# A change to a kernel

A Trainium2 kernel in Tile. Each change is traced through the code before it is run; then its result is given, and at the end why.

## The inputs

From the reference program:

~~~python
D_MODEL = 1024
BATCH = 1
SEQ = 512
DEPTH = 2
N_A_LAYERS = max(1, DEPTH // 2)
N_B_LAYERS = DEPTH - N_A_LAYERS
SSM_GROUP = 16
SSM_GROUPS = D_MODEL // SSM_GROUP
SSM_STATE = 64
STEP_MIN = 1e-3
STEP_MAX = 1e-1
N_HEADS = 16
QK_NOPE_DIM = 64
QK_ROPE_DIM = 32
QK_DIM = QK_NOPE_DIM + QK_ROPE_DIM
V_DIM = 64
Q_LORA_RANK = 384
KV_LORA_RANK = 256
ROPE_THETA = 10000.0
Q_BLOCK = 128
D_FF = -(-8 * D_MODEL // (3 * 256)) * 256
EPS = 1e-6
NEG_INF = -1e30
kernel_name = 'yoco_s5_mla_hybrid'
~~~

The reference program's inputs, by name, type and shape:

~~~text
x: float32 [1, 512, 1024]
positions: int32 [1, 512]
mix_norm: float32 [2, 1024]
ffn_norm: float32 [2, 1024]
ffn_w_gate_up: float32 [2, 1024, 5632]
ffn_w_down: float32 [2, 2816, 1024]
ssm_w_in: float32 [1, 1024, 1024]
ssm_lambda_re: float32 [1, 64, 64]
ssm_lambda_im: float32 [1, 64, 64]
ssm_log_step: float32 [1, 64]
ssm_b_re: float32 [1, 64, 64, 16]
ssm_b_im: float32 [1, 64, 64, 16]
ssm_c_re: float32 [1, 64, 16, 64]
ssm_c_im: float32 [1, 64, 16, 64]
ssm_d: float32 [1, 1024]
ssm_w_glu: float32 [1, 1024, 2048]
kv_in_norm: float32 [1024]
mla_w_kv_a: float32 [1024, 288]
mla_kv_a_norm: float32 [256]
mla_w_kv_b: float32 [256, 2048]
mla_k_nope_norm: float32 [64]
mla_k_rope_norm: float32 [32]
mla_w_q_a: float32 [1, 1024, 384]
mla_q_a_norm: float32 [1, 384]
mla_w_q_b: float32 [1, 384, 1536]
mla_q_nope_norm: float32 [1, 64]
mla_q_rope_norm: float32 [1, 32]
mla_w_o: float32 [1, 1024, 1024]
~~~

## The kernel

This version passes the check below. Parts that the changes do not touch are left out, as marked.

~~~python
from contextlib import ExitStack
import numpy as np
import concourse.bass as bass
from concourse import mybir
F32 = mybir.dt.float32
F32R = mybir.dt.float32r
BF16 = mybir.dt.bfloat16
I32 = mybir.dt.int32
AF = mybir.ActivationFunctionType
ALU = mybir.AluOpType
AX = mybir.AxisListType
PSUM = bass.MemoryType.PSUM
P = 128
D = 1024
S = 512
KD = D // P
DFF = 2816
KF = DFF // P
T = 4
C = S // T
NPAIR = 32
NCT = 8
PPC = NPAIR // NCT
H = 16
RQ = 384
RKV = 256
EPS = 1e-6
MAGIC = 12582912.0
LOG2E = 1.4426950408889634
PI = float(np.float32(np.pi))
def _round12(v):
    m, e = np.frexp(np.float64(v))
    return float(np.ldexp(np.round(m * 4096.0) / 4096.0, e))
INV1 = _round12(1.0 / (2.0 * np.pi))
INV2 = _round12(1.0 / (2.0 * np.pi) - INV1)
INV3 = float(np.float32(1.0 / (2.0 * np.pi) - INV1 - INV2))
LN2H = _round12(np.log(2.0))
LN2L = float(np.float32(np.log(2.0) - LN2H))
TWO_PI_DOWN = float(np.nextafter(np.float32(2.0 * np.pi), np.float32(0.0)))
TWO_PI_SAFE = TWO_PI_DOWN * (1.0 - 2.0 ** -22)
def const_table():
    p = np.arange(P)
    cols = {}
    cols["ident"] = np.eye(P)
    cols["kvec"] = np.broadcast_to(np.concatenate([np.arange(16), 16 * np.arange(8)]), (P, 24))
    cols["rep"] = np.zeros((P, T, P))
    for i in range(T):
        for r in range(32):
            cols["rep"][r, i, i * 32 + r] = 1.0
    cols["rep"] = cols["rep"].reshape(P, T * P)
    cols["g2mask"] = np.stack([((p // 16) % 2) == g2 for g2 in range(2)], axis=1)
    cols["kdelta"] = (p[:, None] % 16) == np.arange(16)[None, :]
    cols["causal"] = np.where(np.arange(P)[None, :] <= p[:, None], 0.0, -1e30)
    inv = np.float32(10000.0) ** (-np.arange(0, 32, 2, dtype=np.float32) / np.float32(32))
    cols["invfreq"] = np.broadcast_to(inv, (P, 16))
    cols["ones"] = np.ones((P, P))
    off, at, parts = {}, 0, []
    for n, a in cols.items():
        off[n] = (at, at + a.shape[1])
        at += a.shape[1]
        parts.append(np.asarray(a, np.float32))
    return np.concatenate(parts, axis=1), off
_CONST, _COFF = const_table()
TCARGS = {"schedule_with_timeline_sim": True}
class Trunk:
    def __init__(self, ctx, tc, a):
        self.ctx, self.tc, self.nc, self.a = ctx, tc, tc.nc, a
        nc = self.nc
        self.const = ctx.enter_context(tc.tile_pool(name="const", bufs=1))
        self.wp = ctx.enter_context(tc.tile_pool(name="wp", bufs=1))
        self.ct = self.const.tile([P, _CONST.shape[1]], F32, name="ctab")
        self.sm = self.const.tile([P, a["smalls"].shape[1]], F32, name="smalls")
        self.x = self.const.tile([P, KD, S], F32, name="x")
        self.hp = ctx.enter_context(tc.tile_pool(name="hp", bufs=1))
        self.eps = self.const.tile([P, 1], F32, name="eps")
        nc.vector.memset(self.eps, EPS)
        self.halfpi = self.const.tile([P, 1], F32, name="halfpi")
        nc.vector.memset(self.halfpi, float(np.pi / 2))
    def c(self, n):
        lo, hi = _COFF[n]
        return self.ct[:, lo:hi]
    def s(self, n):
        lo, hi = self.soff[n]
        return self.sm[:, lo:hi]
    def banks(self, st, **tags):
        self.psp = st.enter_context(self.tc.tile_pool(name="psp", bufs=1, space=PSUM))
        self.nb = tags
    def ps(self, tag="ps"):
        return self.psp.tile([P, 512], F32, name="ps_" + tag, tag=tag, bufs=self.nb[tag])
    def weights(self, src, shape, gain=None):
        nc = self.nc
        cols = int(np.prod(shape))
        w = self.wp.tile([P, 1024], F32, name="w", bufs=2)[:, :cols]
        wh = self.wp.tile([P, 1024], F32R, name="wh", bufs=3)[:, :cols]
        wl = self.wp.tile([P, 1024], F32R, name="wl", bufs=3)[:, :cols]
        nc.sync.dma_start(out=w, in_=src)
        if gain is not None:
            m = cols // gain.shape[1]
            wv = w.rearrange("p (k m) -> p k m", m=m)
            nc.gpsimd.tensor_tensor(out=wv, in0=wv, in1=gain.unsqueeze(2).broadcast_to([P, gain.shape[1], m]), op=ALU.mult)
        nc.scalar.activation(out=wh, in_=w, func=AF.Copy)
        nc.vector.tensor_tensor(out=wl, in0=w, in1=wh.bitcast(F32), op=ALU.subtract)
        if len(shape) > 1:
            names = "abcd"[:len(shape)]
            pat = f"p ({' '.join(names)}) -> p {' '.join(names)}"
            kw = {n: d for n, d in zip(names, shape)}
            wh, wl = wh.rearrange(pat, **kw), wl.rearrange(pat, **kw)
        return wh, wl
    def mm3(self, out, lhs, rhs, start, stop):
        nc = self.nc
        (lh, ll), (rh, rl) = lhs, rhs
        nc.tensor.matmul(out=out, lhsT=lh, rhs=rh, start=start, stop=False)
        nc.tensor.matmul(out=out, lhsT=lh, rhs=rl, start=False, stop=False)
        nc.tensor.matmul(out=out, lhsT=ll, rhs=rh, start=False, stop=stop)
    def products(self, outs, ws, hs, split=False):
        n = len(hs)
        for ks in ((range(n - 1), range(n - 1, n)) if split else (range(n),)):
            for out, w in zip(outs, ws):
                for k in ks:
                    self.mm3(out, (w[0][:, k], w[1][:, k]), hs[k], k == 0, k == n - 1)
    def split(self, hi, lo, src, gain=None):
        nc = self.nc
        if gain is None:
            nc.scalar.activation(out=hi, in_=src, func=AF.Copy)
            nc.vector.tensor_tensor(out=lo, in0=src, in1=hi.bitcast(F32), op=ALU.subtract)
        else:
            nc.scalar.activation(out=hi, in_=src, func=AF.Copy, scale=gain)
            nc.vector.scalar_tensor_tensor(out=lo, in0=src, scalar=gain, in1=hi.bitcast(F32), op0=ALU.mult, op1=ALU.subtract)
    def rsqrt(self, pool, out, src, scale, tag):
        v = self.nc.vector
        shp = list(out.shape)
        x = pool.tile(shp, F32, name=tag + "x")
        t = pool.tile(shp, F32, name=tag + "t")
        y = pool.tile(shp, I32, name=tag + "y")
        v.tensor_scalar(out=x, in0=src, scalar1=scale, scalar2=EPS, op0=ALU.mult, op1=ALU.add)
        v.tensor_scalar(out=y, in0=x.bitcast(I32), scalar1=-0.5, scalar2=1597463007.0, op0=ALU.mult, op1=ALU.add)
        y = y.bitcast(F32)
        for k in range(3):
            v.tensor_tensor(out=t, in0=y, in1=x, op=ALU.mult)
            v.scalar_tensor_tensor(out=t, in0=t, scalar=-0.5, in1=y, op0=ALU.mult, op1=ALU.mult)
            v.scalar_tensor_tensor(out=out if k == 2 else y, in0=t, scalar=1.5, in1=y, op0=ALU.add, op1=ALU.mult)
    def round_off(self, out, src, scale=1.0):
        v = self.nc.vector
        v.tensor_scalar(out=out, in0=src, scalar1=scale, scalar2=MAGIC, op0=ALU.mult, op1=ALU.add)
        v.tensor_scalar(out=out, in0=out, scalar1=-MAGIC, scalar2=None, op0=ALU.add)
    def exp_exact(self, pool, out, src, tag):
        v = self.nc.vector
        shp = list(out.shape)
        x = pool.tile(shp, F32, name=tag + "x")
        n = pool.tile(shp, F32, name=tag + "n")
        r = pool.tile(shp, F32, name=tag + "r")
        q = pool.tile(shp, F32, name=tag + "q")
        e = pool.tile(shp, I32, name=tag + "e")
        v.tensor_scalar(out=x, in0=src, scalar1=-87.0, scalar2=88.0, op0=ALU.max, op1=ALU.min)
        self.round_off(n, x, LOG2E)
        v.scalar_tensor_tensor(out=r, in0=n, scalar=-LN2H, in1=x, op0=ALU.mult, op1=ALU.add)
        v.scalar_tensor_tensor(out=r, in0=n, scalar=-LN2L, in1=r, op0=ALU.mult, op1=ALU.add)
        cs = [1.0 / 5040, 1.0 / 720, 1.0 / 120, 1.0 / 24, 1.0 / 6, 0.5, 1.0]
        v.tensor_scalar(out=q, in0=r, scalar1=cs[0], scalar2=None, op0=ALU.mult)
        for cc in cs[1:]:
            v.scalar_tensor_tensor(out=q, in0=q, scalar=cc, in1=r, op0=ALU.add, op1=ALU.mult)
        v.tensor_scalar(out=e, in0=n, scalar1=127.0, scalar2=8388608.0, op0=ALU.add, op1=ALU.mult)
        v.scalar_tensor_tensor(out=out, in0=q, scalar=1.0, in1=e.bitcast(F32), op0=ALU.add, op1=ALU.mult)
    def turns(self, pool, x, tag):
        v = self.nc.vector
        shp = list(x.shape)
        xh = pool.tile(shp, F32R, name=tag + "xh")
        xl = pool.tile(shp, F32, name=tag + "xl")
        f = pool.tile(shp, F32, name=tag + "f")
        n = pool.tile(shp, F32, name=tag + "n")
        s = pool.tile(shp, F32, name=tag + "s")
        v.tensor_copy(out=xh, in_=x)
        xf = xh.bitcast(F32)
        v.tensor_tensor(out=xl, in0=x, in1=xf, op=ALU.subtract)
        v.tensor_scalar(out=f, in0=xf, scalar1=INV1, scalar2=None, op0=ALU.mult)
        self.round_off(n, f)
        v.tensor_tensor(out=f, in0=f, in1=n, op=ALU.subtract)
        v.tensor_scalar(out=s, in0=xl, scalar1=INV2, scalar2=None, op0=ALU.mult)
        for y, k in ((xf, INV3), (xl, INV1), (xf, INV2)):
            v.scalar_tensor_tensor(out=s, in0=y, scalar=k, in1=s, op0=ALU.mult, op1=ALU.add)
        p = pool.tile(shp, F32, name=tag + "p")
        v.tensor_tensor(out=p, in0=f, in1=s, op=ALU.add)
        self.round_off(n, p)
        v.tensor_tensor(out=p, in0=f, in1=n, op=ALU.subtract)
        v.tensor_tensor(out=p, in0=p, in1=s, op=ALU.add)
        return f, s, p
    def sincos(self, sin, cos, turns):
        nc = self.nc
        nc.scalar.activation(out=sin, in_=turns, func=AF.Sin, scale=TWO_PI_SAFE)
        nc.scalar.activation(out=turns, in_=turns, func=AF.Abs)
        nc.scalar.activation(out=cos, in_=turns, func=AF.Sin, scale=-TWO_PI_SAFE, bias=self.halfpi)
    def load(self):
        nc, a = self.nc, self.a
        nc.sync.dma_start(out=self.sm, in_=a["smalls"])
    def pair(self, k, name):
        return [self.hp.tile([P, S], F32R, name=f"{name}{x}{k}", tag=f"h{x}{k}") for x in "hl"]
    def sumsq(self, k, src=None, acc=None, n="acc"):
        nc = self.nc
        if k == 0:
            acc = self.hp.tile([P, S], F32, name=n)
            nc.scalar.activation(out=acc, in_=self.x[:, k, :] if src is None else src, func=AF.Square)
            return acc
        sq = self.hp.tile([P, S], F32, name="sq", bufs=2)
        nc.scalar.activation(out=sq, in_=self.x[:, k, :] if src is None else src, func=AF.Square)
        nc.gpsimd.tensor_tensor(out=acc, in0=acc, in1=sq, op=ALU.add)
        return acc
    def normed(self, gain, name):
        hs, acc = [], None
        for k in range(KD):
            h = self.pair(k, name)
            self.split(h[0], h[1], self.x[:, k], None if gain is None else self.s(gain)[:, k:k + 1])
            acc = self.sumsq(k, acc=acc)
            hs.append(h)
        return hs, acc
    def s5(self):
        tc, nc, a = self.tc, self.nc, self.a
        with ExitStack() as st:
            self.banks(st, x=4, g=4)
            zp = st.enter_context(tc.tile_pool(name="s5z", bufs=1))
            with ExitStack() as inner:
                zs, gps = self.s5_core(inner, zp)
            for m in range(KD):
                if m >= 2:
                    gps = []
                    for gsel in range(2):
                        w = self.weights(a["w_glu"][2 * m + gsel], (KD, P))
                        ps = self.ps("x")
                        for k in range(KD):
                            self.mm3(ps, (w[0][:, k], w[1][:, k]), zs[k], k == 0, k == KD - 1)
                        gps.append(ps)
                val, gate = gps[2 * m:2 * m + 2] if m < 2 else gps
                sg = self.hp.tile([P, S], F32, name="sg", tag="sq", bufs=2)
                nc.scalar.activation(out=sg, in_=gate, func=AF.Sigmoid)
                nc.vector.tensor_tensor(out=sg, in0=val, in1=sg, op=ALU.mult)
                nc.vector.tensor_tensor(out=self.x[:, m], in0=self.x[:, m], in1=sg, op=ALU.add)
    def s5_core(self, st, zp):
        tc, nc, a = self.tc, self.nc, self.a
        v, g = nc.vector, nc.gpsimd
        sp = st.enter_context(tc.tile_pool(name="s5s", bufs=1))
        hs = []
        w_in = {0: [self.weights(a["w_in"][0], (4, 256))]}
        for k in range(KD):
            nc.sync.dma_start(out=self.x[:, k, :], in_=a["xT"][:, k, :])
            if k == 3:
                w_in[0].append(self.weights(a["w_in"][1], (4, 256)))
        w_in[1] = [self.weights(a["w_in"][2 + hf], (4, 256)) for hf in range(2)]
        nc.scalar.dma_start(out=self.ct, in_=a["consts"])
        bcs_ = {}
        def load_bc(t):
            bcs_[t] = sp.tile([P, PPC, 4, 16], F32, name="bc", bufs=3)
            nc.sync.dma_start(out=bcs_[t], in_=a["ssm_bc"][t])
        for t in range(3):
            load_bc(t)
        for k in range(KD):
            h = [z.rearrange("p (i c) -> p i c", i=T) for z in self.pair(k, "s")]
            self.split(h[0], h[1], self.x[:, k].rearrange("p (c i) -> p i c", i=T), self.s("mix0")[:, k:k + 1])
            hs.append(h)
        cp = st.enter_context(tc.tile_pool(name="s5c", bufs=2))
        sqs = []
        for k in range(KD):
            sqs.append(cp.tile([P, S], F32, name="xsq", tag=("ra", "rb", "rc", "rd")[k % 4]))
            nc.scalar.activation(out=sqs[k], in_=self.x[:, k], func=AF.Square)
        def t32(n, *more):
            return sp.tile([P, NPAIR, *more], F32, name=n)
        def tt(out, x, y, op, eng=v):
            eng.tensor_tensor(out=out, in0=x, in1=y, op=op)
        M_, A_, S_ = ALU.mult, ALU.add, ALU.subtract
        lr, li = self.s("lam_re"), self.s("lam_im")
        step = t32("step")
        self.exp_exact(sp, step, self.s("log_step"), "e")
        th, ls, dr = t32("th"), sp.tile([P, 2, NPAIR], F32, name="ls"), sp.tile([P, 2, NPAIR], F32, name="dr")
        tt(th, li, step, M_)
        tt(ls[:, 0], lr, step, M_)
        v.tensor_scalar(out=ls[:, 1], in0=ls[:, 0], scalar1=float(T), scalar2=None, op0=M_)
        self.exp_exact(sp, dr.rearrange("p a b -> p (a b)"), ls.rearrange("p a b -> p (a b)"), "d")
        decay, rho = dr[:, 0], dr[:, 1]
        f1, s1, ph = self.turns(sp, th, "t")
        F4, n1 = t32("F4"), t32("n1")
        v.tensor_scalar(out=F4, in0=f1, scalar1=float(T), scalar2=None, op0=M_)
        self.round_off(n1, F4)
        tt(F4, F4, n1, S_)
        v.tensor_scalar(out=s1, in0=s1, scalar1=float(T), scalar2=None, op0=M_)
        phi = t32("phi")
        tt(phi, F4, s1, A_)
        phh = sp.tile([P, NPAIR], F32R, name="phh")
        phl = t32("phl")
        v.tensor_copy(out=phh, in_=phi)
        phf = phh.bitcast(F32)
        tt(phl, F4, phf, S_)
        tt(phl, phl, s1, A_)
        sn, cs = t32("sn"), t32("cs")
        bsn, bcs = t32("bsn", 24), t32("bcs", 24)
        self.sincos(sn, cs, ph)
        Ar, Ai, Gr, Gi = t32("Ar", T + 1), t32("Ai", T + 1), t32("Gr", T), t32("Gi", T)
        g.memset(Ar[:, :, 0:1], 1.0)
        g.memset(Ai[:, :, 0:1], 0.0)
        tt(Ar[:, :, 1], decay, cs, M_)
        tt(Ai[:, :, 1], decay, sn, M_)
        mm = cp.tile([P, 4, NPAIR, T], F32, name="mm", tag="W", bufs=1)
        mm = [mm[:, j] for j in range(4)]
        def cmul(orr, oi, ar, ai, br, bi):
            n = orr.shape[2]
            q = [m[:, :, 0:n] for m in mm]
            tt(q[0], ar, br, M_)
            tt(q[1], ai, bi, M_)
            tt(q[2], ar, bi, M_, g)
            tt(q[3], ai, br, M_, g)
            tt(orr, q[0], q[1], S_)
            tt(oi, q[2], q[3], A_, g)
        def bT(x, n):
            return x.broadcast_to([P, NPAIR, n])
        cmul(Ar[:, :, 2:3], Ai[:, :, 2:3], Ar[:, :, 1:2], Ai[:, :, 1:2], Ar[:, :, 1:2], Ai[:, :, 1:2])
        cmul(Ar[:, :, 3:5], Ai[:, :, 3:5], bT(Ar[:, :, 2:3], 2), bT(Ai[:, :, 2:3], 2), Ar[:, :, 1:3], Ai[:, :, 1:3])
# ... lines 314 to 326 left out
        DI = sp.tile([P, NPAIR, 16], F32, name="DI")
        tt(DI[0:32], self.s("dskip")[0:32].unsqueeze(2).broadcast_to([32, NPAIR, 16]),
           self.c("kdelta")[0:32].unsqueeze(1).broadcast_to([32, NPAIR, 16]), M_, g)
        NB = 2
        Wbd = [sp.tile([P, PPC, 2, T, 2, 16], F32, name=f"Wbd{i}") for i in range(NB)]
        Obd = [sp.tile([P, PPC, 2, T, 2, 16], F32, name=f"Obd{i}") for i in range(NB)]
        Kp = [sp.tile([P, PPC, 2 * T - 1, 16], F32, name=f"Kp{i}") for i in range(NB)]
        Xr = [sp.tile([P, PPC, C], F32, name=f"Xr{i}") for i in range(NB)]
        Xi = [sp.tile([P, PPC, C], F32, name=f"Xi{i}") for i in range(NB)]
# ... lines 336 to 343 left out
        def project(half, tag="x"):
            q, i2 = divmod(half, 2)
            if q not in w_in:
                w_in[q] = [self.weights(a["w_in"][2 * q + hf], (4, 256)) for hf in range(2)]
            if i2 == 0:
                Us[q] = cp.tile([P, 2 * PPC, T, 2, 16], F32, name="U")
            ups = self.ps(tag)
            for j in range(2):
                for k in range(KD):
                    w = w_in[q][k // 4]
                    i = 2 * i2 + j
                    self.mm3(ups[:, j * 256:(j + 1) * 256], (hs[k][0][:, i, :], hs[k][1][:, i, :]),
                             (w[0][:, k % 4, :], w[1][:, k % 4, :]), k == 0, k == KD - 1)
            halves[half] = ups
        def evacuate(half):
            q, i2 = divmod(half, 2)
            ups = halves.pop(half)
            for j in range(2):
                i = 2 * i2 + j
                nc.scalar.activation(out=Us[q][:, :, T - 1 - i, :, :], in_=ups[:, j * 256:(j + 1) * 256].rearrange("p (a b k) -> p a b k", a=8, b=2),
                                     func=AF.Copy, scale=rs[:, i:i + 1])
        def coefs(t):
            pr = slice(t * PPC, (t + 1) * PPC)
            b = t % NB
            bc = bcs_.pop(t)
            if t + 3 < NCT:
                load_bc(t + 3)
            B0, B1, C0, C1 = (bc[:, :, j, :] for j in range(4))
            def bb(x, n):
                return x.unsqueeze(2).broadcast_to([P, PPC, n, 16])
            def gg(x, n):
                return x[:, pr, :].unsqueeze(3).broadcast_to([P, PPC, n, 16])
            W = cp.tile([P, PPC, 2, T, 16], F32, name="W", bufs=1)
            for c, (x, y, op) in enumerate(((B0, B1, S_), (B1, B0, A_))):
                ma = cp.tile([P, PPC, T, 16], F32, name="wa", tag="ea")
                mb = cp.tile([P, PPC, T, 16], F32, name="wb", tag="eb")
# ... lines 380 to 382 left out
            E = cp.tile([P, PPC, 2, T + 1, 16], F32, name="E")
            ea = cp.tile([P, PPC, T + 1, 16], F32, name="ea")
            eb = cp.tile([P, PPC, T + 1, 16], F32, name="eb")
# ... lines 386 to 388 left out
            ea2 = cp.tile([P, PPC, T + 1, 16], F32, name="ea")
            eb2 = cp.tile([P, PPC, T + 1, 16], F32, name="eb")
# ... lines 391 to 399 left out
        def base():
            for hf in range(2):
                hs16 = slice(16 * hf, 16 * hf + 16)
                rt, ru, rv, rw = (cp.tile([P, 16, 24], F32, name="tab" + n, tag=n) for n in ("ra", "rb", "rc", "rd"))
                kb = self.c("kvec").unsqueeze(1).broadcast_to([P, 16, 24])
                def b24(x):
                    return x[:, hs16].unsqueeze(2).broadcast_to([P, 16, 24])
                tt(ru, kb, b24(phi), M_)
                tt(rv, kb, b24(phl), M_, g)
# ... lines 409 to 413 left out
        def rotor(t):
            pr = slice(t * PPC, (t + 1) * PPC)
            Sn = cp.tile([P, PPC, C], F32, name="Sn")
            Cs = cp.tile([P, PPC, C], F32, name="Cs")
            t1 = cp.tile([P, PPC, C], F32, name="t1", tag="ra")
            t2 = cp.tile([P, PPC, C], F32, name="t2", tag="rc")
            def lo16(x):
                return x[:, pr, 0:16].unsqueeze(2).broadcast_to([P, PPC, 8, 16])
            def hi16(x):
                return x[:, pr, 16:24].unsqueeze(3).broadcast_to([P, PPC, 8, 16])
            for o, x, y in ((Cs, bcs, bcs), (t1, bsn, bsn), (Sn, bsn, bcs), (t2, bcs, bsn)):
                tt(o.rearrange("p a (b c) -> p a b c", b=8), lo16(x), hi16(y), M_)
# ... lines 426 to 428 left out
        def spread(t):
            for g2 in range(2):
                h = slice(64 * g2, 64 * g2 + 64)
                for c in range(2):
                    nc.scalar.activation(out=Obd[t % NB][h, :, c, :, g2, :], in_=coef[t]["E"][h, :, c, 1:, :], func=AF.Copy)
        def taps(t):
            pr = slice(t * PPC, (t + 1) * PPC)
            b = t % NB
            E = coef[t]["E"]
# ... lines 438 to 446 left out
        def turn_w(t):
            WT = []
            for c in range(2):
                ps_w = self.ps("x")
                for pp in range(PPC):
                    nc.tensor.transpose(out=ps_w[:, pp * P:(pp + 1) * P], in_=Wbd[t % NB][:, pp, c].rearrange("p a b c -> p (a b c)"), identity=ident)
                w = cp.tile([P, PPC, P], F32, name=f"WT{c}", bufs=1)
                nc.scalar.activation(out=w.rearrange("p a b -> p (a b)"), in_=ps_w, func=AF.Copy)
                WT.append(w)
            coef[t]["WT"] = WT
        def toeplitz(t):
            tps = self.ps("x")
            for j in range(T):
                nc.tensor.matmul(out=tps[:, 0:256], lhsT=self.c("rep")[0:32, j * P:(j + 1) * P],
                                 rhs=Kp[t % NB][0:32, :, j:j + T, :].rearrange("p a b c -> p a (b c)"),
                                 start=j == 0, stop=j == T - 1)
            Tb = cp.tile([P, PPC, T, 2, 16], F32, name="Tb")
            for g2 in range(2):
                for hf in range(2):
                    nc.scalar.activation(out=Tb[:, :, 2 * hf:2 * hf + 2, g2, :],
                                         in_=tps[:, 0:256].rearrange("p (a b c) -> p a b c", a=PPC, b=T)[:, :, 2 * hf:2 * hf + 2, :],
                                         func=AF.Copy, scale=self.c("g2mask")[:, g2:g2 + 1])
            coef[t]["Tb"] = Tb
        def turn_u(t):
            uT = cp.tile([P, PPC, C], F32, name="uT")
            ps_u = self.ps("x")
            for pp in range(PPC):
                nc.tensor.transpose(out=ps_u[:, pp * C:(pp + 1) * C],
                                    in_=Us[t // 2][:, (t % 2) * PPC + pp].rearrange("p a b c -> p (a b c)"), identity=ident)
            nc.scalar.activation(out=uT.rearrange("p a b -> p (a b)"), in_=ps_u, func=AF.Copy)
            states[t] = uT
        def scan(t):
            b = t % NB
            Sn, Cs, WT, uT = coef[t]["Sn"], coef[t]["Cs"], coef[t]["WT"], states[t]
            V = []
            for c in range(2):
                ps_v = self.ps("x")
                for pp in range(PPC):
                    nc.tensor.matmul(out=ps_v[:, pp * C:(pp + 1) * C], lhsT=WT[c][:, pp], rhs=uT[:, pp], start=True, stop=True)
                V.append(ps_v.rearrange("p (a b) -> p a b", a=PPC))
            ra, rb, rc, rd = (cp.tile([P, PPC, C], F32, name=n) for n in ("ra", "rb", "rc", "rd"))
            tt(ra, V[0], Cs, M_)
# ... lines 489 to 501 left out
            tt(rb[:, :, :n], rc[:, :, :n], Sn[:, :, :n], M_)
            tt(rd[:, :, :n], rc[:, :, :n], Cs[:, :, :n], M_)
            tt(xr, xr, rb[:, :, :n], S_, g)
            tt(xi, xi, rd[:, :, :n], A_, g)
        def outputs(t):
            b = t % NB
            Tb, uT = coef[t]["Tb"], states[t]
            ps_y = self.ps("x")
            for pp in range(PPC):
                o = ps_y[:, pp * P:(pp + 1) * P]
                nc.tensor.matmul(out=o, lhsT=uT[:, pp], rhs=Tb[:, pp].rearrange("p a b c -> p (a b c)"), start=True, stop=False)
                nc.tensor.matmul(out=o, lhsT=Xr[b][:, pp], rhs=Obd[b][:, pp, 0].rearrange("p a b c -> p (a b c)"), start=False, stop=False)
                nc.tensor.matmul(out=o, lhsT=Xi[b][:, pp], rhs=Obd[b][:, pp, 1].rearrange("p a b c -> p (a b c)"), start=False, stop=True)
            Y = cp.tile([P, T, PPC, 32], F32, name="Y", bufs=1)
            nc.scalar.activation(out=Y.rearrange("p j a k -> p a j k"), in_=ps_y.rearrange("p (a j k) -> p a j k", a=PPC, j=T),
                                 func=AF.Gelu_apprx_tanh)
            states[t] = Y
        def turn_y(t):
            Y = states[t]
            ps_z = self.ps("x")
            for j in range(T):
                nc.tensor.transpose(out=ps_z[:, j * C:(j + 1) * C], in_=Y[:, j].rearrange("p a k -> p (a k)"), identity=ident)
            z = [zp.tile([P, S], F32R, name=f"z{x}{t}") for x in "hl"] if t < 2 else self.pair(t - 2, "z")
            self.split(*[y.rearrange("p (c j) -> p c j", j=T) for y in z], ps_z.rearrange("p (j c) -> p c j", j=T))
            zs.append(z)
        def partial(k):
            if k == 0:
                gps.extend(self.ps("g") for _ in range(4))
            w = self.weights(a["w_glu4"][k], (4, P))
            for m in range(4):
                self.mm3(gps[m], (w[0][:, m], w[1][:, m]), zs[k], k == 0, k == KD - 1)
        project(0)
        project(1)
        for k in range(1, 5):
            tt(sqs[0], sqs[0], sqs[k], A_, g)
        for k in range(6, 8):
            tt(sqs[5], sqs[5], sqs[k], A_)
        rps = self.ps("g")
        for i in range(T):
            for k in (0, 5):
                nc.tensor.matmul(out=rps[:, i:i + 1], lhsT=sqs[k].rearrange("p (c i) -> p i c", i=T)[:, i], rhs=self.c("ones")[:, 0:1],
                                 start=k == 0, stop=k == 5)
        rs = sp.tile([P, T], F32, name="rs")
        self.rsqrt(sp, rs, rps[:, 0:T], 1.0 / D, "n")
        evacuate(0)
        evacuate(1)
        for half in (2, 3):
            project(half)
            evacuate(half)
        coefs(0)
        spread(0)
        turn_u(0)
        taps(0)
        turn_w(0)
        base()
        rotor(0)
        scan(0)
        coefs(1)
        spread(1)
        taps(1)
        turn_w(1)
        toeplitz(0)
        project(4, "g")
        toeplitz(1)
        project(5, "g")
        coefs(2)
        for t in range(NCT):
            if t + 1 < NCT:
                turn_u(t + 1)
            if t < 2:
                evacuate(2 * t + 4)
                evacuate(2 * t + 5)
            if t + 2 < NCT:
                taps(t + 2)
            if t + 1 < NCT:
                rotor(t + 1)
                scan(t + 1)
            if t + 2 < NCT:
                turn_w(t + 2)
            if t == 0:
                project(6)
            outputs(t)
            if t + 2 < NCT:
                toeplitz(t + 2)
            if t == 0:
                project(7)
            if t > 0:
                partial(t - 1)
            turn_y(t)
            if t + 2 < NCT:
                spread(t + 2)
            if t + 3 < NCT:
                coefs(t + 3)
        partial(NCT - 1)
        return zs, gps
    def ffn(self, l, out=None):
        tc, nc, a = self.tc, self.nc, self.a
        v = nc.vector
        wgu, wd = a[f"w_gu{l}"], a[f"w_down{l}"]
        with ExitStack() as st:
            self.banks(st, ps=8)
            fp = st.enter_context(tc.tile_pool(name=f"ffn{l}", bufs=1))
            ah = [fp.tile([P, S], F32R, name=f"ah{k}") for k in range(KF)]
            al = [fp.tile([P, S], F32R, name=f"al{k}") for k in range(KF)]
            hs, acc = self.normed(f"ffn{l}", "f")
            rstd = fp.tile([P, S], F32, name="rstd")
            for j in range(KF):
                ws = [self.weights(wgu[2 * j + half], (KD, P)) for half in range(2)]
                pss = [self.ps() for half in range(2)]
                self.products(pss, ws, hs, split=j == 0)
                if j == 0:
                    sp = self.ps()
                    nc.tensor.matmul(out=sp, lhsT=self.c("ones"), rhs=acc, start=True, stop=True)
                    with tc.tile_pool(name=f"fr{l}", bufs=1) as rp:
                        self.rsqrt(rp, rstd, sp, 1.0 / D, "fr")
                    tp = st.enter_context(tc.tile_pool(name=f"ft{l}", bufs=2))
                gt = tp.tile([P, S], F32, name="gt")
                sg = tp.tile([P, S], F32, name="sg")
                v.tensor_tensor(out=gt, in0=pss[0], in1=rstd, op=ALU.mult)
                nc.scalar.activation(out=sg, in_=gt, func=AF.Silu)
                ut = tp.tile([P, S], F32, name="ut")
                v.tensor_tensor(out=ut, in0=pss[1], in1=rstd, op=ALU.mult)
                v.tensor_tensor(out=ut, in0=ut, in1=sg, op=ALU.mult)
                self.split(ah[j], al[j], ut)
            for m in range(KD):
                ps = self.ps()
                for part, (k0, k1) in enumerate(((0, 8), (8, 16), (16, KF))):
                    w = self.weights(wd[m, :, k0 * P:k1 * P], (k1 - k0, P))
                    for k in range(k0, k1):
                        self.mm3(ps, (w[0][:, k - k0], w[1][:, k - k0]), (ah[k], al[k]), k == 0, k == KF - 1)
                for c in (slice(0, S),) if out is None or m < KD - 1 else (slice(0, S // 2), slice(S // 2, S)):
                    v.tensor_tensor(out=self.x[:, m, c], in0=self.x[:, m, c], in1=ps[:, c], op=ALU.add)
                    if out is not None:
                        nc.sync.dma_start(out=out[:, m, c], in_=self.x[:, m, c])
    def mla(self):
        tc, nc, a = self.tc, self.nc, self.a
        v, g = nc.vector, nc.gpsimd
        M_, A_, S_ = ALU.mult, ALU.add, ALU.subtract
        ident = self.c("ident")
        def tt(out, x, y, op, eng=v):
            eng.tensor_tensor(out=out, in0=x, in1=y, op=op)
        with ExitStack() as st:
            self.banks(st, s=3, pt=2, po=1, a=2)
            hs, acc = self.normed(None, "m")
            lp = st.enter_context(tc.tile_pool(name="mlal", bufs=1))
            self.qp = st.enter_context(tc.tile_pool(name="mlaq", bufs=2))
            ip = st.enter_context(tc.tile_pool(name="mlai", bufs=1))
            pos = ip.tile([P, 4], I32, name="pos")
            nc.scalar.dma_start(out=pos, in_=a["positions"])
            posf = ip.tile([P, 4], F32, name="posf")
            v.tensor_copy(out=posf, in_=pos)
            ang = ip.tile([P, 4, 16], F32, name="ang")
            tt(ang, posf.unsqueeze(2).broadcast_to([P, 4, 16]), self.c("invfreq").unsqueeze(1).broadcast_to([P, 4, 16]), M_)
            _, _, ph = self.turns(ip, ang, "a")
            sn = ip.tile([P, 4, 16], F32, name="sn")
            cs = ip.tile([P, 4, 16], F32, name="cs")
            self.sincos(sn, cs, ph)
            tabs = {}
            for w in ("q", "k"):
                gn = self.s(w + "rope")
                for n, tab, half in (("c1", cs, 0), ("s2", sn, 1), ("s1", sn, 0), ("c2", cs, 1)):
                    z = lp.tile([P, 4, 16], F32, name=f"rt{w}{n}")
                    tt(z, tab, gn[:, 16 * half:16 * half + 16].unsqueeze(1).broadcast_to([P, 4, 16]), M_)
                    tabs[w, n] = z
            maskb = lp.tile([P, P], BF16, name="maskb")
            identb = lp.tile([P, P], BF16, name="identb")
            g.tensor_copy(out=maskb, in_=self.c("causal"))
            g.tensor_copy(out=identb, in_=ident)
            low = {}
            sacc = {}
            kr_raw = ip.tile([32, S], F32, name="krraw")
            specs = [(n, m) for n, nt in (("kr", 1), ("kv", 2), ("q", 3)) for m in range(nt)]
            for group in (specs[:2], *([z] for z in specs[2:])):
                ws = [self.weights(a["w_" + n + "_a"][m], (KD, 32 if n == "kr" else P), self.s("mix1" if n == "q" else "kvin")) for n, m in group]
                pss = [self.ps("a") for _ in group]
                self.products([ps[0:32] if n == "kr" else ps for ps, (n, m) in zip(pss, group)], ws, hs, len(group) > 1)
                for ps, (n, m) in zip(pss, group):
                    if n == "kr":
                        nc.scalar.activation(out=kr_raw, in_=ps[0:32], func=AF.Copy)
                        continue
                    ch = lp.tile([P, S], F32R, name=f"{n}h{m}")
                    cl = lp.tile([P, S], F32R, name=f"{n}l{m}")
                    self.split(ch, cl, ps, self.s(n + "a")[:, m:m + 1])
                    low.setdefault(n, []).append((ch, cl))
                    sacc[n] = self.sumsq(m, ps, sacc.get(n), n + "acc")
            def columns(z):
                cps = self.ps("s")
                for b in range(4):
                    nc.tensor.matmul(out=cps[:, b:b + 1], lhsT=z[:, b * P:(b + 1) * P], rhs=self.c("ones")[:, 0:1], start=True, stop=True)
                return cps[:, 0:4]
            rs = lp.tile([P, 4], F32, name="rs")
            self.rsqrt(ip, rs, columns(acc), 1.0 / D, "r1")
            rs2 = ip.tile([P, 4], F32, name="rs2")
            tt(rs2, rs, rs, M_)
            tf = lp.tile([P, 3, 4], F32, name="tf")
            tfs = lp.tile([P, 3, 4], F32, name="tfs")
            for j, (n, dim) in enumerate((("kv", RKV), ("q", RQ))):
                tr = ip.tile([P, 4], F32, name="tr" + n)
                v.scalar_tensor_tensor(out=tr, in0=columns(sacc[n]), scalar=1.0 / dim, in1=rs2, op0=M_, op1=M_)
                self.rsqrt(ip, tr, tr, 1.0, "r" + n)
                tt(tf[:, j], tr, rs, M_)
                if j == 1:
                    v.tensor_copy(out=tf[:, 2], in_=tf[:, 1])
                for i, hd in ((0, 64),) if j == 0 else ((1, 64), (2, 32)):
                    v.scalar_tensor_tensor(out=tfs[:, i], in0=tf[:, j], scalar=1.0 / hd, in1=tf[:, j], op0=M_, op1=M_)
            v.tensor_scalar(out=tf[:, 1:3], in0=tf[:, 1:3], scalar1=96.0 ** -0.5, scalar2=None, op0=M_)
            kps = self.ps("s")
            for b in range(4):
                nc.tensor.transpose(out=kps[:, 32 * b:32 * b + 32], in_=kr_raw[:, b * P:(b + 1) * P], identity=ident[0:32, 0:32])
            kr = ip.tile([P, 4, 32], F32, name="kr")
            v.tensor_copy(out=kr.rearrange("p a b -> p (a b)"), in_=kps[:, 0:128])
            krs = ip.tile([P, 4, 32], F32, name="krs")
            tt(krs, kr, kr, M_)
            kss = ip.tile([P, 4], F32, name="kss")
            v.reduce_sum(out=kss, in_=krs, axis=AX.X)
            v.scalar_tensor_tensor(out=kss, in0=kss, scalar=1.0 / 32, in1=rs2, op0=M_, op1=M_)
            ksr = ip.tile([P, 4], F32, name="ksr")
            self.rsqrt(ip, ksr, kss, 1.0, "r3")
            tt(ksr, ksr, rs, M_)
            tt(kr, kr, ksr.unsqueeze(2).broadcast_to([P, 4, 32]), M_)
            krot = lp.tile([P, 4, 32], F32, name="krot")
            t1 = ip.tile([P, 4, 16], F32, name="t1")
            t2 = ip.tile([P, 4, 16], F32, name="t2")
# ... lines 725 to 731 left out
    def attention(self, low, krot, tabs, tf, tfs, maskb, identb):
        tc, nc, a = self.tc, self.nc, self.a
        v, g = nc.vector, nc.gpsimd
        M_, A_, S_ = ALU.mult, ALU.add, ALU.subtract
        ident = self.c("ident")
        def tt(out, x, y, op, eng=v):
            eng.tensor_tensor(out=out, in0=x, in1=y, op=op)
# ... lines 739 to 741 left out
        def open_quarter(qt):
            wkv = self.weights(a["w_kv_b"][qt], (2, 512))
            wq = [self.weights(a["w_q_b"][qt, :, 384 * k:384 * (k + n)], (n, 384)) for k, n in ((0, 2), (2, 1))]
            Kt = qp.tile([P, 4, 4, 96], F32, name="Kt")
            Qt = qp.tile([P, 4, 4, 96], F32, name="Qt")
            Vt = qp.tile([P, 4, 2, 192], F32, name="Vt", bufs=3)
            ss = qp.tile([P, 3, 4, 4], F32, name="ss")
            g.memset(Vt[:, :, :, 64:128], 0.0)
            g.tensor_copy(out=Kt[:, :, :, 64:96], in_=krot.unsqueeze(2).broadcast_to([P, 4, 4, 32]))
            quarters[qt] = (wkv, wq, Kt, Qt, Vt, ss)
        def proj_kv(qt, b):
# ... lines 753 to 761 left out
            sq = qp.tile([P, 4, 64], F32, name="sqk")
            tt(sq, Kt[:, b, :, 0:64], Kt[:, b, :, 0:64], M_, g)
            v.reduce_sum(out=ss[:, 0, b], in_=sq, axis=AX.X)
        def proj_q(qt, b):
            wkv, wq, Kt, Qt, Vt, ss = quarters[qt]
            tk = slice(b * P, (b + 1) * P)
            pq = self.ps("a")[:, 0:384]
            for k, (ch, cl) in enumerate(low["q"]):
                self.mm3(pq, (ch[:, tk], cl[:, tk]), tuple(z[:, k % 2] for z in wq[k // 2]), k == 0, k == 2)
            pq3 = pq.rearrange("p (h d) -> p h d", h=4)
            nc.scalar.activation(out=Qt[:, b], in_=pq3, func=AF.Copy)
            sq2 = qp.tile([P, 4, 96], F32, name="sqq")
            nc.scalar.activation(out=sq2, in_=Qt[:, b], func=AF.Square)
            v.reduce_sum(out=ss[:, 1, b], in_=sq2[:, :, 0:64], axis=AX.X)
            v.reduce_sum(out=ss[:, 2, b], in_=sq2[:, :, 64:96], axis=AX.X)
        def close_quarter(qt):
            wkv, wq, Kt, Qt, Vt, ss = quarters[qt]
            sc = qp.tile([P, 3, 4, 4], F32, name="sc")
# ... lines 780 to 782 left out
            def bc(j, n):
                return sc[:, j].unsqueeze(3).broadcast_to([P, 4, 4, n])
            tt(Kt[:, :, :, 0:64], Kt[:, :, :, 0:64], bc(0, 64), M_, g)
            tt(Qt[:, :, :, 64:96], Qt[:, :, :, 64:96], bc(2, 32), M_)
            q1, q2 = Qt[:, :, :, 64:80], Qt[:, :, :, 80:96]
            r1, r2, r3, r4 = (qp.tile([P, 4, 4, 16], F32, name=f"rq{j}", bufs=1) for j in range(4))
# ... lines 789 to 793 left out
        def turn(h, w):
            z = quarters[h // 4][3 if w == "q" else 2]
            ps = self.ps("a")
            for b in range(4):
                nc.tensor.transpose(out=ps[0:96, b * P:(b + 1) * P], in_=z[:, b, h % 4, :], identity=ident)
            o = qp.tile([96, S], F32, name=w + "T")
            nc.scalar.activation(out=o, in_=ps[0:96], func=AF.Copy, scale=self.s(w + "nope")[0:96, 0:1])
            heads[h, w] = o
        def scores(h):
            qT, kT = heads[h, "q"], heads[h, "k"]
            mx = qp.tile([P, 4], F32, name="mx")
            sm = qp.tile([P, 4], F32, name="sm")
            pbs = [None] * 4
            b2 = self.ps("s")
            for i in (0, 2, 1, 3):
                n = (i + 1) * P
                bank = b2 if i in (0, 2) else self.ps("s")
                ps = bank[:, 384:512] if i == 0 else bank[:, 0:n]
                nc.tensor.matmul(out=ps, lhsT=qT[:, i * P:n], rhs=kT[:, 0:n], start=True, stop=False)
                nc.tensor.matmul(out=ps[:, i * P:n], lhsT=identb, rhs=maskb, start=False, stop=True)
                m1, s1 = mx[:, i:i + 1], sm[:, i:i + 1]
                v.reduce_max(out=m1, in_=ps, axis=AX.X, negate=True)
                pb = qp.tile([P, n], F32, name=f"p{i}")
# ... lines 817 to 822 left out
        def turn_p(h, kbs, eng):
            bank = self.ps("pt")
            at = 0
            for kb in kbs:
                for i in range(kb, 4):
                    nc.tensor.transpose(out=bank[:, at + (i - kb) * P:at + (i - kb + 1) * P], in_=heads[h, "p"][i][:, kb * P:(kb + 1) * P],
                                        identity=ident)
                at += S - kb * P
            pt = qp.tile([P, at], F32, name=f"pt{kbs[0]}")
            if eng is v:
                v.tensor_copy(out=pt, in_=bank[:, 0:at])
            else:
                nc.scalar.activation(out=pt, in_=bank[:, 0:at], func=AF.Copy)
            at = 0
            for kb in kbs:
                heads[h, "t", kb] = pt[:, at:at + S - kb * P]
                at += S - kb * P
        def values(h):
            Vt = quarters[h // 4][4]
            e, pr = h % 2, (h % 4) // 2
            if e == 0:
                outs[h // 2] = self.ps("po")
            po = outs[h // 2]
            for kb in range(4):
                nc.tensor.matmul(out=po[:, kb * P:], lhsT=Vt[:, kb, pr, 64 * e:64 * e + 128], rhs=heads[h, "t", kb],
                                 start=e == 0 and kb == 0, stop=e == 1 and kb == 3)
            if e == 1:
                j = h // 2
                os.append(self.pair(j, "o"))
                self.split(os[j][0], os[j][1], po)
        open_quarter(0)
        for b in range(4):
# ... lines 855 to 866 left out
        for h in range(H):
            nq, nb = divmod(h + 7, 4)
            if h + 1 < H:
                scores(h + 1)
# ... lines 871 to 876 left out
            turn_p(h, (2,), v)
            if nb == 0 and nq < 4:
                open_quarter(nq)
            if nq < 4:
                proj_kv(nq, nb)
            values(h)
            if nq < 4:
                proj_q(nq, nb)
                if nb == 3:
                    close_quarter(nq)
        for m in range(KD):
            w = self.weights(a["w_o"][m], (KD, P))
            ps = self.ps(("s", "s", "s", "pt", "pt", "a", "a", "s")[m])
            for k in range(KD):
                self.mm3(ps, (w[0][:, k], w[1][:, k]), os[k], k == 0, k == KD - 1)
            tt(self.x[:, m], self.x[:, m], ps, A_)
def kmaj(w, kt=P):
    K, N = w.shape
    return w.reshape(K // kt, kt, N).transpose(1, 0, 2)
def layout(i):
    f = {k: np.asarray(v) for k, v in i.items()}
    o = {"consts": _CONST}
    o["xT"] = f["x"][0].T.reshape(KD, P, S).transpose(1, 0, 2)
    def gn(z):
        return z.reshape(NPAIR, P).T
    sm = {}
    sm["lam_re"] = gn(f["ssm_lambda_re"][0])
# ... lines 904 to 910 left out
    for n in "qk":
        z = f[f"mla_{n}_nope_norm"].reshape(-1)
        sm[n + "nope"] = np.concatenate([z, one, one])[:, None]
        sm[n + "rope"] = np.broadcast_to(f[f"mla_{n}_rope_norm"].reshape(-1), (P, 32))
    off, at, parts = {}, 0, []
    for n, z in sm.items():
        off[n] = (at, at + z.shape[1])
        at += z.shape[1]
        parts.append(z)
    o["smalls"] = np.concatenate(parts, axis=1)
    bc = [f["ssm_b_re"][0], f["ssm_b_im"][0], f["ssm_c_re"][0].transpose(0, 2, 1), f["ssm_c_im"][0].transpose(0, 2, 1)]
# ... lines 922 to 924 left out
    def mslabs(w):
        K, N = w.shape
        return w.reshape(K // P, P, N // P, P).transpose(2, 1, 0, 3).reshape(N // P, P, (K // P) * P)
    g = mslabs(f["ssm_w_glu"][0])
    o["w_glu4"] = np.stack([g[0], g[KD], g[1], g[KD + 1]]).reshape(4, P, KD, P).transpose(2, 1, 0, 3).reshape(KD, P, 4 * P)
# ... lines 930 to 943 left out
    o["w_o"] = mslabs(f["mla_w_o"][0])
    return {n: np.ascontiguousarray(z) for n, z in o.items()}, off
def trunk(tc, a, off, out, stage=3):
    with ExitStack() as ctx:
        t = Trunk(ctx, tc, a)
        t.soff = off
        t.load()
# ... lines 951 to 958 left out
_OUT = (P, KD, S)
def kernel(**inputs):
# ... lines 961 to 965 left out
    args = {n: nc.dram_tensor(n, z.shape, mybir.dt.from_np(z.dtype), kind="ExternalInput").ap() for n, z in arrays.items()}
    out = nc.dram_tensor("out_0", _OUT, F32, kind="ExternalOutput").ap()
# ... lines 968 to 970 left out
    y = r.results[0]["out_0"]
    return np.ascontiguousarray(y.transpose(2, 1, 0).reshape(1, S, D))
~~~

## The check

Each version is built for the chip and then run in the instruction-level simulator with its race detector on. The run must end, and the outputs must be finite and agree with the reference within bounds. A version can fail by a data race, a semaphore race, a deadlock, NaN or inf, wrong values, a read of memory that it has not written, or a refusal by the build. The simulator fills memory that was never written with NaN and refuses most reads of bytes that still belong to an earlier tile. Tile gives a tile its slot at its first write; tiles of one tag take their slots in the order in which the code first writes them, while other ready work may be reordered; a deadlock over slots is found when the kernel is built.

## Change 1, to the kernel above

~~~diff
--- before.py
+++ after.py
@@ -67,6 +67,7 @@
         self.ctx, self.tc, self.nc, self.a = ctx, tc, tc.nc, a
         nc = self.nc
         self.const = ctx.enter_context(tc.tile_pool(name="const", bufs=1))
+        self.psp = ctx.enter_context(tc.tile_pool(name="psp", bufs=1, space=PSUM))
         self.wp = ctx.enter_context(tc.tile_pool(name="wp", bufs=1))
         self.ct = self.const.tile([P, _CONST.shape[1]], F32, name="ctab")
         self.sm = self.const.tile([P, a["smalls"].shape[1]], F32, name="smalls")
@@ -82,11 +83,16 @@
     def s(self, n):
         lo, hi = self.soff[n]
         return self.sm[:, lo:hi]
-    def banks(self, st, **tags):
-        self.psp = st.enter_context(self.tc.tile_pool(name="psp", bufs=1, space=PSUM))
-        self.nb = tags
+    def banks(self, **tags):
+        at = 0
+        self.nb = {}
+        for n, k in tags.items():
+            self.nb[n] = list(range(at, at + k))
+            at += k
     def ps(self, tag="ps"):
-        return self.psp.tile([P, 512], F32, name="ps_" + tag, tag=tag, bufs=self.nb[tag])
+        i = self.nb[tag].pop(0)
+        self.nb[tag].append(i)
+        return self.psp.tile([P, 512], F32, name="ps_" + tag, tag=f"bank{i}")
     def weights(self, src, shape, gain=None):
         nc = self.nc
         cols = int(np.prod(shape))
@@ -215,7 +221,7 @@
     def s5(self):
         tc, nc, a = self.tc, self.nc, self.a
         with ExitStack() as st:
-            self.banks(st, x=4, g=4)
+            self.banks(g=4, x=4)
             zp = st.enter_context(tc.tile_pool(name="s5z", bufs=1))
             with ExitStack() as inner:
                 zs, gps = self.s5_core(inner, zp)
@@ -579,12 +585,12 @@
             if t + 2 < NCT:
                 turn_w(t + 2)
             if t == 0:
-                project(6)
+                project(6, "g")
             outputs(t)
             if t + 2 < NCT:
                 toeplitz(t + 2)
             if t == 0:
-                project(7)
+                project(7, "g")
             if t > 0:
                 partial(t - 1)
             turn_y(t)
@@ -599,7 +605,7 @@
         v = nc.vector
         wgu, wd = a[f"w_gu{l}"], a[f"w_down{l}"]
         with ExitStack() as st:
-            self.banks(st, ps=8)
+            self.banks(ps=8)
             fp = st.enter_context(tc.tile_pool(name=f"ffn{l}", bufs=1))
             ah = [fp.tile([P, S], F32R, name=f"ah{k}") for k in range(KF)]
             al = [fp.tile([P, S], F32R, name=f"al{k}") for k in range(KF)]
@@ -641,7 +647,7 @@
         def tt(out, x, y, op, eng=v):
             eng.tensor_tensor(out=out, in0=x, in1=y, op=op)
         with ExitStack() as st:
-            self.banks(st, s=3, pt=2, po=1, a=2)
+            self.banks(a=2, pt=2, po=1, s=3)
             hs, acc = self.normed(None, "m")
             lp = st.enter_context(tc.tile_pool(name="mlal", bufs=1))
             self.qp = st.enter_context(tc.tile_pool(name="mlaq", bufs=2))
~~~

### Trace

1. Hunks in order.
- `__init__`: one PSUM pool `psp` with `bufs=1` is opened on `ctx`, between `const` and `wp`.
- `banks`: drops `st`, and builds `self.nb[n]`, a list of bank numbers per role.
- `ps`: pops the first number, appends it again, and makes a `[P, 512]` F32 tile under tag `bank{i}`, with the pool's `bufs=1`.
- `s5`: `banks(g=4, x=4)`, so g = 0..3 and x = 4..7.
- `s5_core` loop: `project(6)` and `project(7)` move from role x to role g.
- `ffn`: `banks(ps=8)`, so 0..7.
- `mla`: `banks(a=2, pt=2, po=1, s=3)`, so a = 0,1, pt = 2,3, po = 4, s = 5,6,7.

2. Space and names. A tile is 512 × 4 = 2048 bytes per partition, one bank, as the Trainium skill's PSUM page gives (8 banks of 2 KiB). Tags bank0..bank7 with one slot each make 8 banks = 16 KiB. Only one PSUM pool now exists in the printed code, since the three phases no longer open one. `self.psp` is set in `__init__`, and `self.nb` is set by `banks` as the first statement of each phase, before any `self.ps`. `load` calls no `ps`. `normed`, called after `banks`, uses only SBUF. All three printed calls of `banks` dropped `st`, and `st` itself is still used for `zp`, `fp` and `lp`. `trunk` is partly left out, so its calls are not seen.

3. What the rotation changes. Formerly a new x tile could take any of four free slots. Now it takes one fixed bank and waits for that bank's previous tile. The question at each use is therefore whether the earlier tile's last access stands before the new tile's first write in the code. If it stands after, the new tile waits for work behind it and the build finds a deadlock.

4. Role g in `s5_core`, by hand.
- `rps = self.ps("g")` takes bank0.
- `project(4, "g")` takes bank1, and `project(5, "g")` takes bank2.
- At t = 0, `project(6, "g")` takes bank3.
- `project(7, "g")` comes round to bank0.

Is `rps` still live there? Its last read is the first operation in `self.rsqrt(sp, rs, rps[:, 0:T], 1.0 / D, "n")`, which precedes `evacuate(0)`. Later code uses the SBUF tile `rs`. Bank0 is free for half 7.

5. The accumulators. `gps.extend(self.ps("g") for _ in range(4))` runs in `partial(0)`, reached at t = 1 by `if t > 0: partial(t - 1)`. The list stands at 1, 2, 3, 0, so gps[0..3] = bank1, bank2, bank3, bank0. Their former tenants are halves 4, 5, 6 and 7.

Halves 4 and 5 are read by `evacuate(2 * t + 4)` and `evacuate(2 * t + 5)` at t = 0. The same lines at t = 1 read halves 6 and 7, near the top of the trip, before `partial(0)` in that trip. `halves.pop(half)` leaves no later reader. All four tenants finish before the accumulators' first writes, which go m = 0..3 in the order of the calls. So no cycle arises.

Had 6 and 7 stayed on x, they would have held fixed x banks through trip 0; the move avoids that.

6. Life of the accumulators. `partial(k)` for k = 0..7 writes gps with `start` at k = 0 and `stop` at k = 7, and nothing else asks for g after `partial(0)`. In `s5`, m = 0 and 1 read `gps[2 * m:2 * m + 2]`. For m = 2..7 two new tiles come from x. The four g banks stay untouched until `ffn`. Is there a second `first_mm` inside an open group's bank? Each accumulator owns a whole bank, so its bits are cleared only by its own first matmul.

7. Role x, counting printed calls.
- `project(0..3)`: banks 4, 5, 6, 7. Halves 0 and 1 stay live over `rsqrt`, and are evacuated before `project(2)`.
- `turn_u(0)`: 4. `turn_w(0)`: 5, 6. `scan(0)`: 7, 4. `turn_w(1)`: 5, 6. `toeplitz(0)`: 7. `toeplitz(1)`: 4.
- t = 0: `turn_u(1)` 5, `scan(1)` 6, 7, `turn_w(2)` 4, 5, `outputs(0)` 6, `toeplitz(2)` 7, `turn_y(0)` 4.

Apart from the halves of `project`, which `evacuate` reads, each printed tile is read inside its own function: `uT`, `w` and `Tb` by ScalarE copies, `Y` by a ScalarE activation, `ps_z` by `split`. `scan` holds two at most, and its readers are partly left out, as are `taps`, `coefs`, `rotor` and `base`. If one of them calls `ps`, the phase shifts, but a tile consumed locally still ends before its bank comes round four calls later.

Middle trip, t = 3: turn_u 1, scan 2, turn_w 2, outputs 1, toeplitz 1, turn_y 1, eight printed calls, hence two whole rounds. Last trip, t = 7: outputs and turn_y only. The final m loop uses two per trip, read by the sigmoid and the multiply.

8. `ffn`. At j = 0 `pss` takes banks 0 and 1, and `sp = self.ps()` takes bank2. The split order of `products` writes bank0 then bank1, matching call order. `sp` is read by `rsqrt` straight away; `pss` by `gt` and `ut` in the same trip. j = 1 takes 3, 4, and so on round 8. Down projection: one bank per m, read by the residual add. Crossing from s5: bank0..3 held accumulators read at m = 0, 1, and bank4..7 were read in m ≤ 7, all earlier in the code. Tile orders a slot's new tenant after the old tile's accessors, so a phase exit that closed the pool is not needed for that ordering.

9. `mla`. Group one takes both a banks for kr and kv0; kr is copied to `kr_raw`, kv0 goes through `split` and `sumsq`. Later groups alternate 0, 1. `columns`: bank5 for `acc`, 6 for kv, 7 for q, each consumed by the enclosing call. `kps` returns to 5, whose tenant was read by `rsqrt` long before.

10. `scores`. `b2` takes one s bank for i = 0 and 2; i = 1 and 3 take two more. Three calls per head return to the same order: `b2` is always first and first written at i = 0. Is `b2` written after its reading has begun, as a PSUM collision? Columns 384:512 and then 0:384 are written, with `reduce_max` of i = 0 between; Tile serializes same-bank accesses of two engines within a tensor. The exponent lines are left out.

11. The rest of attention. `turn_p` alternates banks 2, 3 and copies out at once. `values` takes bank4 on even h and frees it in `split` on odd h, before the next even h. Printed a users (`proj_q`, `turn`) consume locally; `proj_kv` is partly hidden. Output projection: s, s, s, pt, pt, a, a, s; the eighth reuses the bank of m = 0, read by the add there.

12. Operands. Tile shape, dtype and engine accesses are unchanged; half 6 and 7 in g have the same 512 columns, split into two sequential 256-column groups. No GpSimd or DMA operand moves to PSUM, so the Trainium skill's ban on those is respected.

13. Weighing. Nothing found fails on the printed lines. The riskiest new access is `project(7, "g")` in the bank of `rps`, followed by gps[3] in that same bank; the `rsqrt` read and `evacuate(7)` at t = 1 close it. What remains is a hidden `ps` user with a long-lived tile, which would show as a deadlock over slots. The forecast is a pass.

Verdict before the run: it passes the check (chance of passing: 90 in 100).

### Result

The version passed the check.

## Why change 1 passed

A near version deadlocked:

~~~text
DeadlockException: Deadlock detected!
Tile U_1000 (needed by I-1170, InstActivation from kernel.py::369) is waiting for a slot of tag 'U' (without tag= or offset=, a tile's tag is its name) of pool 's5c' (bufs=2); all of that tag's slots are held by U_459, U_773.
Tile Cs_1504 (needed by I-1507, InstTensorTensor from kernel.py::272) is waiting for a slot of tag 'Cs' (without tag= or offset=, a tile's tag is its name) of pool 's5c' (bufs=2); all of that tag's slots are held by Cs_1186, Cs_1348.
[cut]
~~~

From that version to this one:

~~~diff
--- before.py
+++ after.py
@@ -586,10 +586,10 @@
                 turn_w(t + 2)
             if t == 0:
-                project(6)
+                project(6, "g")
             outputs(t)
             if t + 2 < NCT:
                 toeplitz(t + 2)
             if t == 0:
-                project(7)
+                project(7, "g")
             if t > 0:
                 partial(t - 1)
~~~

The weak place is halves 6 and 7. `evacuate(6)` at t = 1 first writes `Us[3]`. Tag `U` of `s5c` has two slots, so it needs the slot of `Us[1]`, whose last reader is `turn_u(3)` at t = 2. Both halves therefore keep their banks past their own trip.

In this version `project(6, "g")` and `project(7, "g")` put them in bank3 and bank0. Only gps[2] and gps[3] in `partial(0)` wait for those banks, and `turn_u(3)` needs nothing from `partial(0)`.

On role x, by the printed calls, half 6 takes bank6 and half 7 bank5. `turn_y(0)` and the second matmul group of `scan(2)` then wait for the evacuations. `turn_w(3)` waits for `scan(2)` through `WT` (`bufs=1`), and `turn_u(3)` takes bank7 after `turn_w(3)`. That closes the cycle.

The message fits: U_1000 is likely `Us[3]`, held by U_459 and U_773, likely `Us[1]` and `Us[2]`; Cs_1504 is likely that of `rotor(4)`, stalled behind `scan(2)`. In the first kernel, x tiles took any free slot of four. The message shows tiles that wait for held slots; that a slot is held until its tile's last access is Tile's release rule, which neither the message nor the stated check spells out.

On a chip. No chip run of this version is shown, and a pass in the simulator leaves that open.

The trace in hindsight. The forecast was right. Steps 4 and 5 decided it: the g rotation leaves `rps` and halves 4 to 7 with no reader that depends on the accumulators. The last sentence of step 3 is false: a last access that stands later in the code does not by itself make a deadlock. `evacuate(6)` at t = 1 first writes `Us[3]` and stands before `turn_u(3)` at t = 2, the last read of `Us[1]`, whose slot it needs; yet this version passes, since other ready work may be reordered. A deadlock over slots needs a cycle of waits.

Step 5 is incomplete. It orders the evacuations by their place in trip 1 and never follows tag `U`, which makes `evacuate(6)` wait for `turn_u(3)` at t = 2. It saw that x would be held, but only "through trip 0", and did not follow it to a cycle.

Steps 7, 10 and 11 leaned on left-out lines; the pass settles, for the build and the simulator, the doubt about a hidden long-lived `ps` user.

To carry over. When a free-slot PSUM tag is replaced by fixed rotating banks, trace each tile held across trips through its evacuation, including the SBUF slot that the evacuation must wait for, and check that the release needs no later tile of the same bank.
